# A change to a kernel

A Trainium2 kernel in Tile for eight cores. Each change is traced through the code before it is run; then its result is given, and at the end why.

## The inputs

From the reference program:

~~~python
D_MODEL = 1024
BATCH = 1
SEQ = 1024
DEPTH = 1
HEAD_DIM = 64
NSA_HEADS = 8
NSA_KV_HEADS = 2
SWA_HEADS = 8
SWA_KV_HEADS = 2
CMP_BLOCK = 32
CMP_STRIDE = 16
CMP_HIDDEN = 256
SLC_BLOCK = 64
N_SELECT = 16
NSA_WINDOW = 512
SWA_WINDOW = 128
Q_BLOCK = 128
RMS_EPS = 1e-6
NEG = -1e30
BIG = 1e30
NSA_WIDTH = NSA_HEADS * HEAD_DIM
SWA_WIDTH = SWA_HEADS * HEAD_DIM
KV_NSA = NSA_KV_HEADS * HEAD_DIM
KV_SWA = SWA_KV_HEADS * HEAD_DIM
SPLIT_SIZES = (NSA_WIDTH, 2 * KV_NSA, 2 * KV_NSA, 2 * KV_NSA, 3 * NSA_HEADS, NSA_WIDTH,
               SWA_WIDTH, 2 * KV_SWA, SWA_WIDTH, 2 * D_MODEL)
D_IN = sum(SPLIT_SIZES)
kernel_name = 'hybrid_nsa_swa_sink_gated_block'
_drawn_inputs = setup_float32
def setup_float32(seed: int = 0) -> dict:
    key = jax.random.key(0)
    ks = jax.random.split(key, 20)
    D, L, dh = D_MODEL, DEPTH, HEAD_DIM
    nrm = lambda k, shape, fan: jax.random.normal(k, shape, jnp.float32) * (fan ** -0.5)
    return {
        'x': jax.random.normal(ks[0], (BATCH, SEQ, D), jnp.float32),
        'c': jax.random.normal(ks[1], (BATCH, D), jnp.float32),
        'w_ada': nrm(ks[2], (L, D, 3 * D), D) * 0.5,
        'b_ada': 0.01 * jax.random.normal(ks[3], (L, 3 * D), jnp.float32),
        'g_pre': 1.0 + 0.05 * jax.random.normal(ks[4], (L, D), jnp.float32),
        'g_post': 1.0 + 0.05 * jax.random.normal(ks[5], (L, D), jnp.float32),
        'w_in': nrm(ks[6], (L, D, D_IN), D),
        'pe_cmp_k': 0.02 * jax.random.normal(ks[7], (L, CMP_BLOCK, dh), jnp.float32),
        'pe_cmp_v': 0.02 * jax.random.normal(ks[8], (L, CMP_BLOCK, dh), jnp.float32),
        'w_cmp_k1': nrm(ks[9], (L, CMP_BLOCK * dh, CMP_HIDDEN), CMP_BLOCK * dh),
        'w_cmp_k2': nrm(ks[10], (L, CMP_HIDDEN, dh), CMP_HIDDEN),
        'w_cmp_v1': nrm(ks[11], (L, CMP_BLOCK * dh, CMP_HIDDEN), CMP_BLOCK * dh),
        'w_cmp_v2': nrm(ks[12], (L, CMP_HIDDEN, dh), CMP_HIDDEN),
        'w_o_nsa': nrm(ks[13], (L, NSA_WIDTH, D), NSA_WIDTH),
        'w_o_swa': nrm(ks[14], (L, SWA_WIDTH, D), SWA_WIDTH),
        'w_out': nrm(ks[15], (L, D, D), D),
        'sinks': jax.random.normal(ks[16], (L, SWA_HEADS), jnp.float32),
    }
def setup_float32(seed=0):
    import zlib
    import numpy as np
    out = dict(_drawn_inputs(seed))
    spreads = {}
    factors = {'b_ada': 4.259, 'pe_cmp_k': 64.0, 'pe_cmp_v': 8.0}
    for name, (base, spread) in spreads.items():
        noise = np.random.default_rng([zlib.crc32(name.encode()), seed]).standard_normal(out[name].shape)
        drawn = base * np.exp(spread * noise) if base else spread * noise
        out[name] = __import__('jax').numpy.asarray(drawn.astype(out[name].dtype))
    for name, factor in factors.items():
        out[name] = (out[name] * factor).astype(out[name].dtype)
    return out
def setup_inputs():
    return {k: jnp.asarray(v).astype(jnp.bfloat16) for k, v in setup_float32(0).items()}
~~~

## The kernel

This version passes the check below. Parts that the changes do not touch are left out, as marked.

~~~python
import functools
import ml_dtypes
import numpy as np
import concourse.bass as bass
from concourse import mybir
from concourse.kernels.custom_comms.operand import DstId
from concourse.libnrt import get_dma_mask_from_physical, logical_to_physical_core_id
BF = mybir.dt.bfloat16
F32 = mybir.dt.float32
ACT = mybir.ActivationFunctionType
ALU = mybir.AluOpType
AX = mybir.AxisListType
N = 8
S = 1024
D = 1024
P = 128
DH = 64
NCB = 63
NEG = -1e30
EPS = 1e-6
KA = 100
SINK = 64
def input_shard_spec():
    ax = ("core_a", "core_b", "hbm")
    return {
        "x": (None, "hbm", None),
        "w_cmp_k1": (None, None, ("core_b", "hbm")),
        "w_cmp_v1": (None, None, ("core_b", "hbm")),
    }
def _const_tables():
    i = np.arange(P)
    ident = np.eye(P)
    q, k = i[:, None], i[None, :]
    diag_s = np.where(k > q, NEG, 0.0)
    far_s = np.where(k <= q, NEG, 0.0)
    qpos = np.arange(S)
    end = 16 * np.arange(NCB) + 31
    cm = np.where(qpos[:, None] >= end[None, :], 0.0, NEG)
    cm_s = cm.reshape(8, P, NCB).transpose(1, 0, 2).reshape(P, 8 * NCB)
    ones = np.ones((P, P))
    c1 = np.concatenate([ident, 32.0 * ident, ones, diag_s, far_s, cm_s], 1)
    cm_t = np.full((P, S), NEG)
    cm_t[:NCB] = cm.T
    cm_t[SINK] = 0.0
    return c1.astype(ml_dtypes.bfloat16), cm_t.astype(ml_dtypes.bfloat16)
def _aug_tables():
    t = np.zeros((8, 5, KA - 64, S), np.float64)
    j = np.arange(S)
    end = 16 * np.arange(64) + 31
    for h in range(8):
        sl = 2.0 ** (-(h + 1))
        t[h, 0, 32] = 1.0
        t[h, 0, 33] = 1.0
        t[h, 0, 34] = -sl * (j // 128) * 128
        t[h, 0, 35] = -sl * (j % 128)
        for kind, row in ((1, 0), (2, 1), (3, 3)):
            t[h, kind, row] = 1.0
            t[h, kind, 32] = sl * (j // 128) * 128
            t[h, kind, 33] = sl * (j % 128)
            t[h, kind, 34] = 1.0
            t[h, kind, 35] = 1.0
        t[h, 4, 2, :64] = 1.0
        t[h, 4, 32, :64] = sl * (end // 128) * 128
        t[h, 4, 33, :64] = sl * (end % 128)
        t[h, 4, 34, :64] = 1.0
        t[h, 4, 35, :64] = 1.0
        t[h, 4, 3, SINK] = 1.0
    return t.astype(ml_dtypes.bfloat16)
@functools.cache
def _phys(node, logical):
    return logical_to_physical_core_id(logical, node, trn_type="TRN2")
def _chip(arm):
    r = arm.logical % N
    base = arm.logical - r
    return r, [_phys(arm.node_id_4, base + t) for t in range(N)], int(arm) % 128
def _masks(me, cores, per):
    order = sorted(range(len(cores)), key=lambda t: bin(get_dma_mask_from_physical(me, cores[t])).count("1"))
    taken, out = 0, [0] * len(cores)
    for t in order:
        free = get_dma_mask_from_physical(me, cores[t]) & ~taken
        mine = [e for e in range(16) if free >> e & 1][:per]
        assert len(mine) == per
        out[t] = sum(1 << e for e in mine)
        taken |= out[t]
    return out
def kernel(tc, ins, outs):
# ... lines 87 to 90 left out
    c1_d = nc.inline_tensor(c1_np, name="tab_c1")
    cmt_d = nc.inline_tensor(cmt_np, name="tab_cmt")
    aug_d = nc.inline_tensor(_aug_tables(), name="tab_aug")
    ET = mybir.EngineType
    with tc.sbuf_pool(name="sb", bufs=1) as sb, tc.sbuf_pool(name="wk", bufs=2) as wk, tc.psum_pool(
        name="ps", bufs=6
    ) as psA, tc.psum_pool(name="pso", bufs=2) as psO:
        def T(name, shape, dt=BF):
            return sb.tile(shape, dt, name=name)
        def bank():
            return psA.tile([P, 512], F32, name="bank", tag="bank")
        def tileO():
            return psO.tile([P, 512], F32, name="op", tag="op")
# ... lines 104 to 121 left out
        def row_of(r, ph):
            return (r % 2) * 512 + ph * 256 + (r // 2) * 64
        with tc.collective(replica_groups=[list(range(N))], shared_outs=shared, sems=14) as cc, tc.manual_schedule(
            engines={ET.SP, ET.PE}
        ):
# ... lines 127 to 132 left out
            def transfer(arm, phys, mask, sem, pieces):
                to = DstId(rid=arm.pa.rid, pnc=phys % N)
                return bass.RemoteDMATransfer(
                    dma_engine_mask=mask,
                    pieces=[
                        ([src], [bass.Dst(dst, rid=to.rid, pnc=to.pnc, write_sem=sem.sem)]) for src, dst in pieces
                    ],
                )
            def exchange(build, local=None):
                for arm in tc.SwitchCoreId([ET.Pool], n=512):
                    r, cores, me = _chip(arm)
                    tr = build(arm, r, cores, me)
                    if tr:
                        cc.remote_dma_fused(tr, local_sem=local)
            x_h = T("x_h", [P, 4, D])
            xv = ins["x"][0].rearrange("(t p) d -> p t d", p=P)
            cT = T("cT", [P, 8])
            bT = T("bT", [P, 3])
            gpre = T("gpre", [P, 8])
            epsd = T("epsd", [P, 2], F32)
            nc.vector.memset(epsd[:, 0:1], EPS * D)
            nc.vector.memset(epsd[:, 1:2], EPS)
            warm = T("warm", [P, 1], F32)
            c1 = T("c1", list(c1_np.shape))
            w_ada = T("w_ada", [P, 8, 384])
            wav = ins["w_ada"][0].rearrange("(k p) c -> p k c", p=P)
            nc.sync.dma_start(out=x_h[:, 0:1, :], in_=xv[:, 0:1, :])
            nc.scalar.dma_start(out=c1[:, 0:384], in_=c1_d[:, 0:384])
            nc.scalar.dma_start(out=cT[:], in_=ins["c"][0].rearrange("(k p) -> p k", p=P))
            nc.scalar.activation(out=warm[:], in_=epsd[:, 0:1], func=ACT.Sqrt)
            nc.sync.dma_start(out=x_h[:, 1:2, :], in_=xv[:, 1:2, :])
            nc.sync.dma_start(out=x_h[:, 2:4, :], in_=xv[:, 2:4, :])
            pid = nc.sync.partition_id()
            nc.sync.dma_start(out=w_ada[:, :, 0:256], in_=wav[:, :, bass.ds(pid * 256, 256)])
            nc.sync.dma_start(out=bT[:, 0:2], in_=ins["b_ada"][0, bass.ds(pid * 256, 256)].rearrange("(j p) -> p j", p=P))
            ident = c1[:, 0:128]
            ident32 = c1[:, 128:256]
            ones = c1[:, 256:384]
            diag_s = c1[:, 384:512]
            far_s = c1[:, 512:640]
            cm_s = c1[:, 640 : 640 + 8 * NCB]
            w_sb = T("w_sb", [P, 8, 384])
            ws = T("ws", [P, 8, 384])
            wv = w_in[0].rearrange("(k p) c -> p k c", p=P)
            def wload(c0, n, col):
                nc.sync.dma_start(out=w_sb[:, :, c0 : c0 + n], in_=wv[:, :, bass.ds(col, n)])
            br = pid % 4
            gr = pid // 4
            kcol = 512 + br * 256 + (br // 3) * 1048 + gr * 64
            wload(0, 64, kcol)
            wload(64, 64, kcol + 128)
            nc.sync.dma_start(out=gpre[:], in_=ins["g_pre"][0].rearrange("(k p) -> p k", p=P))
            vsend = T("vsend", [P, 8, 65])
            vc = T("vc", [P, 130])
            negw = T("negw", [P, 8, 68])
            kc = T("kc", [P, P])
            pm = T("pm", [P, 8, 4, 4], F32)
            nc.gpsimd.memset(vsend[:], 1.0)
            nc.gpsimd.memset(negw[:], 0.0)
            nc.gpsimd.memset(vc[:], 0.0)
            nc.gpsimd.memset(vc[0:NCB, 64:65], 1.0)
            nc.gpsimd.memset(vc[SINK : SINK + 1, 129:130], 1.0)
            nc.gpsimd.memset(kc[0:64, :], 0.0)
            nc.gpsimd.memset(hid_mine[:], 0.0)
            nc.gpsimd.memset(gi_mine[:], 2.0)
            nc.gpsimd.memset(pm[:], 1e29)
            nc.gpsimd.memset(pm[:, :, 2, 0], 0.0)
            def norm(i):
                xt = x_h[:, i, :]
                ss = wk.tile([P, 1], F32, name="ss", bufs=4)
                if i % 2 == 0:
                    junk = wk.tile([P, D], BF, name="junk", bufs=1)
                    nc.scalar.activation(out=junk[:], in_=xt, func=ACT.Square, accum_out=ss[:])
                else:
                    junk2 = wk.tile([P, D], BF, name="junk2", bufs=1)
                    nc.vector.scalar_tensor_tensor(
                        out=junk2[:], in0=xt, scalar=1.0, in1=xt, op0=ALU.mult, op1=ALU.mult, accum_out=ss[:]
                    )
                rs = wk.tile([P, 1], F32, name="rs", bufs=4)
                nc.scalar.activation(out=rs[:], in_=ss[:], func=ACT.Sqrt, bias=epsd[:, 0:1])
                nc.vector.reciprocal(out=rs[:], in_=rs[:])
                dg = wk.tile([P, P], BF, name="dg", bufs=4)
                nc.vector.tensor_scalar(out=dg[:], in0=ident32, scalar1=rs[:], scalar2=None, op0=ALU.mult)
                for h in range(2):
                    tp = bank()
                    for k in range(4):
                        kk = 4 * h + k
                        nc.tensor.matmul(tp[:, k * P : (k + 1) * P], lhsT=x_h[:, i, kk * P : (kk + 1) * P], rhs=dg[:], start=True, stop=True)
                    dst = xn_mine[:, i, 4 * h : 4 * h + 4, :].rearrange("p k r -> p (k r)")
                    if h:
                        nc.scalar.copy(out=dst, in_=tp[:])
                    else:
                        nc.vector.tensor_copy(out=dst, in_=tp[:])
                def send_xn(arm, r, cores, me):
                    pair = [cores[r], cores[r ^ 1]]
                    m = _masks(me, pair, 8)
                    src = xn_mine[:, i].rearrange("p k s -> p (k s)")
                    dst = xn_all[:, (r % 2) * 4 + i].rearrange("p k s -> p (k s)")
                    return [transfer(arm, pair[t], m[t], e0, [(src, dst)]) for t in range(2)]
# ... lines 232 to 235 left out
            for _ in range(10):
                nc.tensor.matmul(idle[:], lhsT=wm0[:, 0:P], rhs=wm0[:], start=True, stop=True)
            norm(0)
            norm(1)
            mps = bank()
            for j in range(2):
                for k in range(8):
                    nc.tensor.matmul(
                        mps[:, j : j + 1], lhsT=w_ada[:, k, j * P : (j + 1) * P], rhs=cT[:, k : k + 1], start=k == 0, stop=k == 7
                    )
            nc.vector.tensor_tensor(out=mod_mine[:], in0=mps[:, 0:2], in1=bT[:, 0:2], op=ALU.add)
            def send_mod(arm, r, cores, me):
                m = _masks(me, cores, 2)
                return [transfer(arm, cores[t], m[t], e1, [(mod_mine[:], mod_all[:, r, :])]) for t in range(N)]
# ... lines 250 to 253 left out
            for _ in range(5):
                nc.tensor.matmul(idle[:], lhsT=ident, rhs=x_h[:, 0, 0:512], start=True, stop=True)
            nc.scalar.activation(out=warm[:], in_=xn_mine[:, 3, 7, 0:1], func=ACT.Tanh)
            nc.vector.tensor_copy(out=w_sb[:, 0, 128:130], in_=xn_mine[:, 3, 3, 126:128])
# ... lines 258 to 260 left out
            wg = T("wg", [P, 8, 24])
            nc.sync.dma_start(out=wg[:], in_=wv[:, :, 1280:1304])
            pe = T("pe", [32, 128])
            nc.sync.dma_start(out=pe[:, 0:64], in_=ins["pe_cmp_k"][0])
            nc.sync.dma_start(out=pe[:, 64:128], in_=ins["pe_cmp_v"][0])
            w1 = T("w1", [P, 32, 64])
            for kv, name in enumerate(("w_cmp_k1", "w_cmp_v1")):
                nc.sync.dma_start(
                    out=w1[64 * kv : 64 * kv + 64], in_=ins[name][0].rearrange("(t d) c -> d t c", t=32)
                )
            cc.wait_inc(e1, 16, acquire=[mod_all[:]])
            mod = mod_all[:].rearrange("p r j -> p (r j)")
            amul = T("amul", [P, 8], F32)
            nc.vector.scalar_tensor_tensor(out=amul[:], in0=mod[:, 8:16], scalar=1.0, in1=gpre[:], op0=ALU.add, op1=ALU.mult)
            hT = T("hT", [P, 8, P])
            pid_p = nc.gpsimd.partition_id()
            xn_halves = xn_mine[:].rearrange("p (f t) k (h r) -> p f t k h r", f=2, h=2)
            for k in range(8):
                nc.gpsimd.tensor_scalar(
                    out=hT[:, k, :].rearrange("p (f r) -> p f r", f=2),
                    in0=xn_halves[:, :, bass.ds(pid_p // 4, 1), k, bass.ds((pid_p // 2) % 2, 1), :].rearrange(
# ... lines 282 to 285 left out
                    op0=ALU.mult,
                    op1=ALU.add,
                )
            shf = T("shf", [P, 8])
# ... lines 290 to 297 left out
            def bias(j):
                for k in range(8):
                    nc.tensor.matmul(
                        bps[:, j : j + 1], lhsT=w_sb[:, k, j * P : (j + 1) * P], rhs=shf[:, k : k + 1], start=k == 0, stop=k == 7
                    )
            bias(0)
            idle = bank()
            for _ in range(5):
                nc.tensor.matmul(idle[:], lhsT=ident, rhs=x_h[:, 0, 0:512], start=True, stop=True)
            nc.vector.tensor_copy(out=bc[:, 0:1], in_=bps[:, 0:1])
            for k in range(8):
                nc.scalar.mul(out=ws[:, k, 128:256], in_=w_sb[:, k, 128:256], mul=amul[:, k : k + 1])
            cc.wait_inc(e0, 64, acquire=[xn_all[:]])
            def proj(j, h, between=None):
                ps = bank()
                for k in range(8):
                    if k == 4 and between:
                        between()
                    nc.tensor.matmul(
                        ps[:], lhsT=ws[:, k, j * P : (j + 1) * P], rhs=xn_all[:, 4 * h : 4 * h + 4, k, :], start=k == 0, stop=k == 7
                    )
                return ps
            kvT = T("kvT", [P, S])
            def values_of(h):
                vps = psO.tile([P, 4, 64], BF, name="vps", tag="op")
                for t in range(4):
                    nc.tensor.transpose(vps[:, t, :], kvT[64:128, (4 * h + t) * P : (4 * h + t + 1) * P], c1[64:128, 64:128])
                nc.vector.tensor_copy(out=vsend[:, 4 * h : 4 * h + 4, 0:64], in_=vps[:])
                def send_kv(arm, r, cores, me):
                    mates = cores[r - r % 4 : r - r % 4 + 4]
                    m = _masks(me, mates, 4)
                    b = r % 4
                    hs = slice(h * 512, (h + 1) * 512)
                    if b == 0:
                        pieces = [(kvT[:, hs], kraw[:, hs])]
                    else:
                        n = "swb"[b - 1]
                        vs = slice(4 * h, 4 * h + 4)
                        pieces = [
                            (kvT[0:64, hs], ka[n][0:64, hs]),
# ... lines 338 to 341 left out
            def kv_out(h, ps):
                m = h * 512 + (256 if h else 512)
                nc.vector.tensor_scalar(
                    out=kvT[:, h * 512 : m], in0=ps[:, 0 : m - h * 512], scalar1=bc[:, 0:1], scalar2=None, op0=ALU.add
                )
                if h:
                    nc.scalar.activation(out=kvT[:, m : m + 256], in_=ps[:, 256:512], func=ACT.Identity, bias=bc[:, 0:1])
# ... lines 349 to 355 left out
            def hidden(col, n, rhs):
                for t in range(32):
                    for kv in range(2):
                        pr = slice(64 * kv, 64 * kv + 64)
                        nc.tensor.matmul(hps[pr, col : col + n], lhsT=w1[pr, t, :], rhs=rhs(pr, t), start=t == 0, stop=t == 31)
            def positions():
                pps = psO.tile([P, 32], BF, name="pps", tag="op")
                nc.tensor.transpose(pps[:], pe[:], c1[0:32, 0:32])
                nc.vector.tensor_copy(out=peT[:], in_=pps[:])
                hidden(64, 1, lambda pr, t: peT[pr, t : t + 1])
                nc.vector.tensor_copy(out=hb[:, 0:1], in_=hps[:, 64:65])
                nc.vector.tensor_scalar(out=hb[:, 1:2], in0=hps[:, 64:65], scalar1=0.5, scalar2=None, op0=ALU.mult)
            q2 = T("q2", [P, 2, S])
            qa, qb = q2[:, 0, :], q2[:, 1, :]
            for h in range(2):
                hs = slice(h * 512, (h + 1) * 512)
                ps = proj(1, h, None if h else lambda: values_of(1))
                if h == 0:
                    positions()
                nc.vector.tensor_scalar(
                    out=qa[0:64, hs], in0=ps[0:64, :], scalar1=0.125, scalar2=bc[0:64, 3:4], op0=ALU.mult, op1=ALU.add
                )
                nc.scalar.activation(out=qb[0:64, hs], in_=ps[64:128, :], func=ACT.Identity, scale=0.125, bias=bc[64:128, 3:4])
            zs = T("zs", [P, S])
            def z_half(h, between=None):
                ps = proj(2, h, between)
                thz = wk.tile([P, 512], BF, name="thz", bufs=1)
                zl = wk.tile([P, 512], BF, name="zl", bufs=1)
                nc.scalar.activation(out=thz[:], in_=ps[:], func=ACT.Tanh, scale=0.5, bias=bc[:, 4:5])
                nc.scalar.activation(out=zl[:], in_=ps[:], func=ACT.Identity, bias=bc[:, 2:3])
                zh = zs[:, h * 512 : (h + 1) * 512]
                nc.gpsimd.tensor_tensor(out=zh, in0=thz[:], in1=zl[:], op=ALU.mult)
                nc.gpsimd.tensor_tensor(out=zh, in0=zh, in1=zl[:], op=ALU.add)
            wb = {"s": (ka["s"], va["s"], qa), "w": (ka["w"], va["w"], qa), "b": (ka["b"], va["b"], qb)}
            def blocks(b, i):
                lo = {"s": 0, "w": max(0, i - 4), "b": max(0, i - 1)}[b]
                far = {"s": -1, "w": i - 4, "b": i - 1}[b]
                return [(j, "diag" if j == i else "far" if j == far else "") for j in range(lo, i + 1)]
            def row_max_unit(i, unit):
                qs = slice(i * P, (i + 1) * P)
                ps = bank()
                segs = []
                for u, (b, j, m, part) in enumerate(unit):
                    if segs and segs[-1][0] == b:
                        segs[-1][2] += 1
                        segs[-1][4].append(m)
                    else:
                        segs.append([b, u, 1, j, [m], part])
                for b, u0, n, j0, ms, _ in segs:
                    kt, _, qt = wb[b]
                    masked = [(u, m) for u, m in enumerate(ms) if m]
                    nc.tensor.matmul(
                        ps[:, u0 * P : (u0 + n) * P], lhsT=qt[0:KA, qs], rhs=kt[0:KA, j0 * P : (j0 + n) * P], start=True, stop=not masked
                    )
                    for x, (u, m) in enumerate(masked):
                        nc.tensor.matmul(
                            ps[:, (u0 + u) * P : (u0 + u + 1) * P],
                            lhsT=ident,
                            rhs=diag_s if m == "diag" else far_s,
                            start=False,
                            stop=x == len(masked) - 1,
                        )
                for b, u0, n, _, _, part in segs:
                    nc.vector.tensor_reduce(
                        out=pm[:, i, "swcb".index(b), part : part + 1], in_=ps[:, u0 * P : (u0 + n) * P], axis=AX.X, op=ALU.max, negate=True
                    )
            def row_max_units(i):
                blk = [("b", j, m, 0) for j, m in blocks("b", i)]
                for b in "ws":
                    bl = blocks(b, i)
                    if b == "s" and len(blk) % 4 and len(bl) > 4 - len(blk) % 4 and len(bl) <= 4:
                        blk += [None] * (4 - len(blk) % 4)
                    base = len(blk)
                    parts = [(base + u) // 4 for u in range(len(bl))]
                    for u, (j, m) in enumerate(bl):
                        blk.append((b, j, m, parts[u] - parts[0]))
                res = []
                for u in range(0, len(blk), 4):
                    res.append([x for x in blk[u : u + 4] if x])
                return res
            def put_max(i):
                nc.vector.tensor_reduce(out=negw[:, i, 64:68], in_=pm[:, i], axis=AX.X, op=ALU.min)
                ps = bank()
                nc.tensor.matmul(ps[0:68, 0:128], lhsT=negw[:, i, :], rhs=ident, start=True, stop=True)
                nc.scalar.copy(out=q2[64:68, :, i * P : (i + 1) * P], in_=ps[64:68, 0:128].unsqueeze(1).to_broadcast([4, 2, P]))
            def scores(unit):
                ps = bank()
                for u, (i, b, j, m, _, _) in enumerate(unit):
                    qs = slice(i * P, (i + 1) * P)
                    c = slice(u * P, (u + 1) * P)
                    if b == "c":
                        nc.tensor.matmul(ps[:, c], lhsT=ident, rhs=cmt[:, qs], start=True, stop=False)
                        nc.tensor.matmul(ps[:, c], lhsT=kc[0:KA, :], rhs=qa[0:KA, qs], start=False, stop=True)
                    else:
                        kt, _, qt = wb[b]
                        nc.tensor.matmul(ps[:, c], lhsT=kt[0:KA, j * P : (j + 1) * P], rhs=qt[0:KA, qs], start=True, stop=True)
                w = len(unit) * P
                pt = wk.tile([P, 512], BF, name="pt", bufs=6)
                nc.scalar.activation(out=pt[:, :w], in_=ps[:, :w], func=ACT.Exp)
                for u, (i, b, j, m, _, _) in enumerate(unit):
                    c = slice(u * P, (u + 1) * P)
                    if m == "diag":
                        nc.gpsimd.affine_select(
                            out=pt[:, c], in_=pt[:, c], pattern=[[1, P]], base=0, channel_multiplier=-1, compare_op=ALU.is_ge, fill=0.0
                        )
                    elif m == "far":
                        nc.gpsimd.affine_select(
                            out=pt[:, c], in_=pt[:, c], pattern=[[-1, P]], base=-1, channel_multiplier=1, compare_op=ALU.is_ge, fill=0.0
                        )
                return pt
            ops = {}
            ons = {}
            def values(unit, pt):
                for u, (i, b, j, m, first, last) in enumerate(unit):
                    if i not in ops:
                        ops[i] = tileO()
                    op = ops[i]
                    lhsT = pt[:, u * P : (u + 1) * P]
                    if b == "c":
                        nc.tensor.matmul(op[:, 65:130], lhsT=lhsT, rhs=vc[:, 65:130], start=False, stop=True)
                        nc.tensor.matmul(op[:, 0:65], lhsT=lhsT, rhs=vc[:, 0:65], start=True, stop=True)
                        finish_a(i)
                    else:
                        o0 = {"b": 65, "w": 130, "s": 195}[b]
                        nc.tensor.matmul(
                            op[:, o0 : o0 + 65], lhsT=lhsT, rhs=wb[b][1][:, j, :], start=first, stop=last and b != "b"
                        )
            def finish_a(i):
                o4 = ops[i][:, 0:260].rearrange("p (b c) -> p b c", c=65)
                sm = wk.tile([P, 4], F32, name="sm")
                nc.vector.scalar_tensor_tensor(
                    out=sm[:], in0=o4[:, :, 64], scalar=1e-30, in1=gi[:, i, :], op0=ALU.max, op1=ALU.mult
                )
                rc = wk.tile([P, 4], F32, name="rc")
                nc.vector.reciprocal(out=rc[:], in_=sm[:])
                on = ons[i] = wk.tile([P, 4, 64], BF, name="on")
                nc.vector.tensor_tensor(
                    out=on[:], in0=o4[:, :, 0:64], in1=rc[:].unsqueeze(2).to_broadcast([P, 4, 64]), op=ALU.mult
                )
            ogT = T("ogT", [P, S])
            def finish_b(i):
                qs = slice(i * P, (i + 1) * P)
                on = ons.pop(i)
                ops.pop(i)
                tp = bank()[:, 0:128]
                nc.tensor.matmul(tp[64:128, :], lhsT=on[:, 1, :], rhs=ident, start=True, stop=True)
                for n, b in enumerate((0, 2, 3)):
                    nc.tensor.matmul(tp[0:64, :], lhsT=on[:, b, :], rhs=ident, start=n == 0, stop=n == 2)
                nc.vector.tensor_tensor(out=ogT[:, qs], in0=tp, in1=zs[:, qs], op=ALU.mult)
            def merge(g):
                ps = bank()
                for c in range(4):
                    for k in range(8):
                        nc.tensor.matmul(
                            ps[:, c * P : (c + 1) * P],
                            lhsT=wm[:, k, (4 * g + c) * P : (4 * g + c + 1) * P],
                            rhs=hT[:, k, :],
                            start=k == 0,
                            stop=k == 7,
                        )
                nc.scalar.activation(out=mt_all[:, g].rearrange("p c r -> p (c r)"), in_=ps[:], func=ACT.Tanh, scale=0.5)
            mt_all = T("mt_all", [P, 4, 4, P])
            def gate_row():
# ... lines 519 to 522 left out
                for k in range(4):
                    for h in range(2):
                        nc.tensor.matmul(
                            ps[64 * h : 64 * h + 64, k * P : (k + 1) * P],
                            lhsT=gp[:, 4 * h + k : 4 * h + k + 1].to_broadcast([P, 64]),
                            rhs=ident,
                            start=True,
                            stop=True,
                        )
                nc.scalar.copy(out=grow[:], in_=ps[:])
            def row_max(i):
                for u in row_max_units(i):
                    row_max_unit(i, u)
            gpost = T("gpost", [P, 8])
            def aug(dst, kind, n):
                nc.sync.dma_start(out=dst, in_=aug_d[bass.ds(pid, 1), kind, :, :n].rearrange("o r c -> (o r) c"))
            nc.vector.tensor_copy(out=qa[64:KA, 0:2], in_=vsend[64:KA, 7, 62:64])
            nc.vector.tensor_copy(out=w_sb[:, 0, 256:258], in_=vsend[:, 7, 62:64])
            nc.vector.tensor_copy(out=w_sb[:, 0, 320:322], in_=vsend[:, 7, 62:64])
            nc.vector.tensor_copy(out=w_ada[:, 0, 256:258], in_=vsend[:, 7, 62:64])
            sink = T("sink", [P, 1])
            nc.sync.dma_start(out=sink[:], in_=ins["sinks"][0:1, bass.ds(pid, 1)].broadcast_to([P, 1]))
            aug(qa[64:KA], 0, S)
            aug(qb[64:KA], 0, S)
            aug(ka["s"][64:KA], 1, S)
            aug(ka["w"][64:KA], 2, S)
            aug(ka["b"][64:KA], 3, S)
            nc.sync.dma_start(out=c1[:, 384:], in_=c1_d[:, 384:])
            nc.sync.dma_start(out=w_ada[:, :, 256:384], in_=wav[:, :, bass.ds(pid * 128 + 2048, 128)])
            nc.sync.dma_start(out=bT[:, 2:3], in_=ins["b_ada"][0, bass.ds(pid * 128 + 2048, 128)].rearrange("(j p) -> p j", p=P))
            wload(256, 64, pid * 64 + 1304)
            wload(320, 64, pid * 64 + 2584)
            aug(kc[64:KA], 4, P)
            w2 = T("w2", [P, 2, 2, 64])
            nc.sync.dma_start(out=w2[:, 0], in_=ins["w_cmp_k2"][0].rearrange("(c p) d -> p c d", p=P))
            nc.sync.dma_start(out=w2[:, 1], in_=ins["w_cmp_v2"][0].rearrange("(c p) d -> p c d", p=P))
            cmt = T("cmt", [P, S])
            nc.sync.dma_start(out=cmt[:], in_=cmt_d[:, :])
            nc.sync.dma_start(out=gpost[:], in_=ins["g_post"][0].rearrange("(k p) -> p k", p=P))
            nc.sync.dma_start(out=kc[96:97, SINK : SINK + 1], in_=ins["sinks"][0:1, bass.ds(pid, 1)])
            xres = T("xres", [P, 2, 512])
            gps = bank()
            for k in range(8):
                nc.tensor.matmul(gps[:, 0:24], lhsT=hT[:, k, :], rhs=wg[:, k, :], start=k == 0, stop=k == 7)
            gx = T("gx", [P, 24], F32)
            nc.scalar.activation(out=gx[:], in_=gps[:, 0:24], func=ACT.Tanh, scale=0.5)
            nc.vector.tensor_scalar(out=gx[:], in0=gx[:], scalar1=0.25, scalar2=0.25, op0=ALU.mult, op1=ALU.add)
            nc.vector.tensor_scalar(out=gx[:], in0=gx[:], scalar1=1e-30, scalar2=None, op0=ALU.max)
            for c, j in ((0, 0), (2, 2), (3, 1)):
                nc.vector.reciprocal(out=gi_mine[:, :, c], in_=gx[:, 8 * j : 8 * j + 8])
            def send_branch(arm, r, cores, me):
                m = _masks(me, cores, 2)
                res = []
                for t in range(N):
                    pieces = []
                    for ph in range(2):
                        r0 = row_of(r, ph)
                        pieces.append((gi_mine[64 * ph : 64 * ph + 64, t, :], gi[r0 % P : r0 % P + 64, r0 // P, :]))
                    res.append(transfer(arm, cores[t], m[t], eb, pieces))
                return res
            exchange(send_branch, loc)
            grow = T("grow", [P, 512])
            def gate_send():
                mps = bank()
                for k in range(8):
                    nc.tensor.matmul(mps[:, 0:1], lhsT=w_ada[:, k, 256:384], rhs=cT[:, k : k + 1], start=k == 0, stop=k == 7)
                nc.vector.tensor_tensor(out=gate_mine[:], in0=mps[:, 0:1], in1=bT[:, 2:3], op=ALU.add)
                def send_gate(arm, r, cores, me):
                    m = _masks(me, cores, 2)
                    return [transfer(arm, cores[t], m[t], eg, [(gate_mine[:], gate_all[:, r, :])]) for t in range(N)]
                exchange(send_gate, loc)
            nsink = T("nsink", [P, 1], F32)
            nc.vector.tensor_scalar(out=nsink[:], in0=sink[:], scalar1=-1.0, scalar2=None, op0=ALU.mult)
            nc.vector.tensor_scalar(out=pm[:, :, 3, 3], in0=pm[:, :, 3, 3], scalar1=nsink[:], scalar2=None, op0=ALU.min)
            cc.wait_inc(e2, 32, acquire=[kraw[:]] + [ka[b][0:64, :] for b in ka] + [va[b][:] for b in va])
            kr = kraw[:].rearrange("p (b t) -> p b t", t=16)
            hidden(0, NCB, lambda pr, t: kr[pr, t // 16 : t // 16 + NCB, t % 16])
            hth = T("hth", [P, 64], F32)
            hsb = T("hsb", [P, 64], F32)
            nc.scalar.activation(out=hth[:, 0:NCB], in_=hps[:, 0:NCB], func=ACT.Tanh, scale=0.5, bias=hb[:, 1:2])
            nc.vector.tensor_scalar(out=hsb[:, 0:NCB], in0=hps[:, 0:NCB], scalar1=hb[:, 0:1], scalar2=None, op0=ALU.add)
            nc.vector.scalar_tensor_tensor(
                out=hid_mine[:, 0:NCB], in0=hth[:, 0:NCB], scalar=1.0, in1=hsb[:, 0:NCB], op0=ALU.add, op1=ALU.mult
            )
            def send_hid(arm, r, cores, me):
                mates = cores[r - r % 4 : r - r % 4 + 4]
                m = _masks(me, mates, 4)
                b = r % 4
                pieces = [
                    (hid_mine[64 * v : 64 * v + 64], hid[64 * (b % 2) : 64 * (b % 2) + 64, b // 2, 64 * v : 64 * v + 64])
                    for v in range(2)
                ]
                return [transfer(arm, mates[t], m[t], e5, pieces) for t in range(4)]
            exchange(send_hid, loc)
            gate_send()
            cc.wait_inc(
                loc,
                16 * 10,
                acquire_for_writing=[xn_mine[:], mod_mine[:], kvT[:], vsend[:], gate_mine[:], hid_mine[:], gi_mine[:]],
                block_collective=True,
            )
            wm = T("wm", [P, 8, 2 * D])
# ... lines 625 to 630 left out
            for h in range(2):
                nc.sync.dma_start(out=wm[:, :, h * D : (h + 1) * D], in_=wv[:, :, 3096 + h * D : 3096 + (h + 1) * D])
            nc.sync.dma_start(out=woa[:], in_=ins["w_o_nsa"][0].rearrange("(k p) d -> p k d", p=P))
            nc.sync.dma_start(out=wob[:], in_=ins["w_o_swa"][0].rearrange("(k p) d -> p k d", p=P))
            for h in range(2):
                nc.sync.dma_start(
                    out=xres[64 * h : 64 * h + 64],
                    in_=xg[bass.ds(pid // 2, 1), :, :, h * 512 : (h + 1) * 512].rearrange("o p f c -> (o p) f c"),
                )
            nc.sync.dma_start(out=wout[:], in_=ins["w_out"][0].rearrange("(k p) d -> p k d", p=P))
            def finish_cmp():
                cc.wait_inc(e5, 16, acquire=[hid[:]])
                kcp = bank()
                for c in range(2):
                    nc.tensor.matmul(kcp[0:64, 0:NCB], lhsT=w2[:, 0, c, :], rhs=hid[:, c, 0:NCB], start=c == 0, stop=c == 1)
                for c in range(2):
                    nc.tensor.matmul(kcp[0:NCB, 64:128], lhsT=hid[:, c, 64 : 64 + NCB], rhs=w2[:, 1, c, :], start=c == 0, stop=c == 1)
                nc.vector.tensor_scalar(out=kc[0:64, :NCB], in0=kcp[0:64, 0:NCB], scalar1=0.5, scalar2=None, op0=ALU.mult)
                nc.scalar.mul(out=vc[0:NCB, 0:64], in_=kcp[0:NCB, 64:128], mul=0.5)
            def max_cmp():
                cps = bank()
                nc.tensor.matmul(cps[:, 0 : 8 * NCB], lhsT=ident, rhs=cm_s, start=True, stop=False)
                for t in range(8):
                    nc.tensor.matmul(
                        cps[:, t * NCB : (t + 1) * NCB], lhsT=qa[0:KA, t * P : (t + 1) * P], rhs=kc[0:KA, 0:NCB], start=False, stop=t == 7
                    )
                nc.vector.tensor_reduce(
                    out=pm[:, :, 2, 0], in_=cps[:, 0 : 8 * NCB].rearrange("p (t c) -> p t c", t=8), axis=AX.X, op=ALU.max, negate=True
                )
            row_max(0)
# ... lines 661 to 676 left out
            def output_u(ph):
                cc.wait_inc(e3[ph], 16, acquire=[rec_a[:, ph], rec_b[:, ph]])
                for h in range(2):
# ... lines 680 to 691 left out
                    for n, src in enumerate((ya, yb)):
                        t = wk.tile([P, 4, 64], BF, name=f"t{n}")
                        t12.append(t)
                        nc.vector.scalar_tensor_tensor(
# ... lines 696 to 698 left out
                            in1=src[:, 0:256].rearrange("p (c r) -> p c r", c=4),
                            op0=ALU.add,
                            op1=ALU.mult,
                        )
                    nc.vector.tensor_tensor(out=us[ph][:, 4 * h : 4 * h + 4, :], in0=t12[0][:], in1=t12[1][:], op=ALU.add)
            def output_y(ph, between=None):
                yo = [bank() for _ in range(2)]
                for kk in range(2):
                    if kk and between:
                        between()
                    for n in range(2):
# ... lines 710 to 719 left out
                for n in range(2):
                    jk = wk.tile([P, 256], BF, name="jk")
                    nc.scalar.activation(out=jk[:], in_=yo[n][:, 0:256], func=ACT.Square, scale=0.5, accum_out=yss[:, ph, n : n + 1])
                for n in range(2):
                    if n == 1:
                        stats(ph)
                    nc.vector.tensor_tensor(out=yg[:, ph, n, :], in0=yo[n][:, 0:256], in1=grow[:, n * 256 : (n + 1) * 256], op=ALU.mult)
            def stats(ph):
                nc.vector.tensor_tensor(out=ysum[:, ph : ph + 1], in0=yss[:, ph, 0:1], in1=yss[:, ph, 1:2], op=ALU.add)
                for h in range(2):
                    nc.vector.tensor_scalar(
                        out=yb0[64 * h : 64 * h + 64, ph : ph + 1],
                        in0=ysum[64 - 64 * h : 128 - 64 * h, ph : ph + 1],
                        scalar1=4.0 / D,
                        scalar2=4.0 * EPS,
                        op0=ALU.mult,
                        op1=ALU.add,
                    )
            def output_fin(ph):
                nc.scalar.activation(out=yrs[:, ph : ph + 1], in_=ysum[:, ph : ph + 1], func=ACT.Sqrt, bias=yb0[:, ph : ph + 1], scale=4.0 / D)
                nc.vector.reciprocal(out=yrs[:, ph : ph + 1], in_=yrs[:, ph : ph + 1])
                for n in range(2):
                    sl = slice(n * 256, (n + 1) * 256)
                    nc.vector.scalar_tensor_tensor(
                        out=fin[:, ph, n, :], in0=yg[:, ph, n, :], scalar=yrs[:, ph : ph + 1], in1=xres[:, ph, sl], op0=ALU.mult, op1=ALU.add
                    )
                    def send_out(arm, r, cores, me):
                        m = _masks(me, [cores[0]], 8)[0]
                        return [transfer(arm, cores[0], m, e4[2 * ph + n], [(fin[:, ph, n, :], rec_o[:, ph, r, sl])])]
                    exchange(send_out, loc4)
            def store(ph):
                rows = out[0].rearrange("(e f g p) c -> f p g e c", e=2, f=2, g=4)[ph]
                for arm in tc.SwitchCoreId([ET.Pool, ET.SP, ET.Activation], n=512):
                    r, cores, me = _chip(arm)
                    if r == 0:
                        for n in range(2):
                            sl = slice(n * 256, (n + 1) * 256)
                            cc.wait_inc(e4[2 * ph + n], 64, acquire=[rec_o[:, ph, :, sl]])
                            for h, eng in enumerate((nc.sync, nc.scalar)):
                                c0 = h * 512 + n * 256
                                for e in range(2):
# ... lines 761 to 764 left out
            def send_o(ph):
                def build(arm, r, cores, me):
                    m = _masks(me, cores, 2)
                    pr = slice(64 * (r % 2), 64 * (r % 2) + 64)
                    res = []
                    for t in range(N):
                        rows = slice(row_of(t, ph), row_of(t, ph) + 64)
                        pieces = [(ogT[0:64, rows], rec_a[pr, ph, r // 2, :]), (ogT[64:128, rows], rec_b[pr, ph, r // 2, :])]
                        res.append(transfer(arm, cores[t], m[t], e3[ph], pieces))
                    return res
                exchange(build)
            SEQ = [0, 4, 1, 5, 2, 6, 3, 7]
            POS = {i: n for n, i in enumerate(SEQ)}
            AHEAD = 2
            LAG = 2
# ... lines 780 to 782 left out
            def drain(keep):
                while len(pending) > keep:
                    unit, pt = pending.pop(0)
                    for x in [x for x in due if due[x] <= step or any(POS[x] == POS[y[0]] - 2 for y in unit)]:
                        del due[x]
                        finish_b(x)
                        if POS[x] == 3:
                            send_o(0)
                    values(unit, pt)
                    for x in unit:
                        if x[1] == "c":
                            due[x[0]] = step + 2
            for pos, i in enumerate(SEQ):
                blk = [(SEQ[pos - 1], "c", 0, "", True, True)] if pos > 1 and pos != 4 else []
                for b in "wsb":
                    bl = blocks(b, i)
# ... lines 799 to 844 left out
            store(1)
            cc.wait_inc(loc4, 32, acquire_for_writing=[fin[:]], block_collective=True)
~~~

## The check

Each version is built for the chip and then run in the instruction-level simulator with its race detector on. The run must end, and the outputs must be finite and agree with the reference within bounds. A version can fail by a data race, a semaphore race, a deadlock, NaN or inf, wrong values, a read of memory that it has not written, or a refusal by the build. The simulator fills memory that was never written with NaN and refuses most reads of bytes that still belong to an earlier tile. Tile gives a tile its slot at its first write; tiles of one tag take their slots in the order in which the code first writes them, while other ready work may be reordered; a deadlock over slots is found when the kernel is built.

## Change 1, to the kernel above

~~~diff
--- before.py
+++ after.py
@@ -38,7 +38,8 @@
     cm = np.where(qpos[:, None] >= end[None, :], 0.0, NEG)
     cm_s = cm.reshape(8, P, NCB).transpose(1, 0, 2).reshape(P, 8 * NCB)
     ones = np.ones((P, P))
-    c1 = np.concatenate([ident, 32.0 * ident, ones, diag_s, far_s, cm_s], 1)
+    run = np.concatenate([far_s, np.zeros((P, 3 * P)), diag_s], 1)
+    c1 = np.concatenate([ident, 32.0 * ident, ones, run, far_s, diag_s, cm_s], 1)
     cm_t = np.full((P, S), NEG)
     cm_t[:NCB] = cm.T
     cm_t[SINK] = 0.0
@@ -168,9 +169,9 @@
             ident = c1[:, 0:128]
             ident32 = c1[:, 128:256]
             ones = c1[:, 256:384]
-            diag_s = c1[:, 384:512]
-            far_s = c1[:, 512:640]
-            cm_s = c1[:, 640 : 640 + 8 * NCB]
+            run_s = c1[:, 384:1024]
+            pair_s = c1[:, 1024:1280]
+            cm_s = c1[:, 1280 : 1280 + 8 * NCB]
             w_sb = T("w_sb", [P, 8, 384])
             ws = T("ws", [P, 8, 384])
             wv = w_in[0].rearrange("(k p) c -> p k c", p=P)
@@ -401,24 +402,28 @@
                         segs[-1][4].append(m)
                     else:
                         segs.append([b, u, 1, j, [m], part])
-                for b, u0, n, j0, ms, _ in segs:
+                for b, u0, n, j0, ms, part in segs:
                     kt, _, qt = wb[b]
-                    masked = [(u, m) for u, m in enumerate(ms) if m]
-                    nc.tensor.matmul(
-                        ps[:, u0 * P : (u0 + n) * P], lhsT=qt[0:KA, qs], rhs=kt[0:KA, j0 * P : (j0 + n) * P], start=True, stop=not masked
-                    )
-                    for x, (u, m) in enumerate(masked):
-                        nc.tensor.matmul(
-                            ps[:, (u0 + u) * P : (u0 + u + 1) * P],
-                            lhsT=ident,
-                            rhs=diag_s if m == "diag" else far_s,
-                            start=False,
-                            stop=x == len(masked) - 1,
+                    c = slice(u0 * P, (u0 + n) * P)
+                    nc.tensor.matmul(ps[:, c], lhsT=qt[0:KA, qs], rhs=kt[0:KA, j0 * P : (j0 + n) * P], start=True, stop=True)
+                for b, u0, n, j0, ms, part in segs:
+                    c = slice(u0 * P, (u0 + n) * P)
+                    res = pm[:, i, "swcb".index(b), part : part + 1]
+                    if any(ms):
+                        m0 = (j0 - i + 1 if b == "b" else j0 - i + 4) * P
+                        nc.vector.tensor_tensor_reduce(
+                            out=rmj[:, 0 : n * P],
+                            in0=ps[:, c],
+                            in1=(pair_s if b == "b" else run_s)[:, m0 : m0 + n * P],
+                            scale=-1.0,
+                            scalar=1e29,
+                            op0=ALU.add,
+                            op1=ALU.min,
+                            accum_out=res,
                         )
-                for b, u0, n, _, _, part in segs:
-                    nc.vector.tensor_reduce(
-                        out=pm[:, i, "swcb".index(b), part : part + 1], in_=ps[:, u0 * P : (u0 + n) * P], axis=AX.X, op=ALU.max, negate=True
-                    )
+                    else:
+                        nc.vector.tensor_reduce(out=res, in_=ps[:, c], axis=AX.X, op=ALU.max, negate=True)
+            rmj = T("rmj", [P, 512])
             def row_max_units(i):
                 blk = [("b", j, m, 0) for j, m in blocks("b", i)]
                 for b in "ws":
@@ -444,8 +449,9 @@
                     qs = slice(i * P, (i + 1) * P)
                     c = slice(u * P, (u + 1) * P)
                     if b == "c":
-                        nc.tensor.matmul(ps[:, c], lhsT=ident, rhs=cmt[:, qs], start=True, stop=False)
-                        nc.tensor.matmul(ps[:, c], lhsT=kc[0:KA, :], rhs=qa[0:KA, qs], start=False, stop=True)
+                        if i == 0:
+                            nc.tensor.matmul(ps[:, c], lhsT=ident, rhs=cmt[:, qs], start=True, stop=False)
+                        nc.tensor.matmul(ps[:, c], lhsT=kc[0:KA, :], rhs=qa[0:KA, qs], start=i > 0, stop=True)
                     else:
                         kt, _, qt = wb[b]
                         nc.tensor.matmul(ps[:, c], lhsT=kt[0:KA, j * P : (j + 1) * P], rhs=qt[0:KA, qs], start=True, stop=True)
@@ -454,6 +460,16 @@
                 nc.scalar.activation(out=pt[:, :w], in_=ps[:, :w], func=ACT.Exp)
                 for u, (i, b, j, m, _, _) in enumerate(unit):
                     c = slice(u * P, (u + 1) * P)
+                    if b == "c" and i > 0:
+                        nc.gpsimd.affine_select(
+                            out=pt[0:64, c],
+                            in_=pt[0:64, c],
+                            pattern=[[1, P]],
+                            base=i * P - 31,
+                            channel_multiplier=-16,
+                            compare_op=ALU.is_ge,
+                            fill=0.0,
+                        )
                     if m == "diag":
                         nc.gpsimd.affine_select(
                             out=pt[:, c], in_=pt[:, c], pattern=[[1, P]], base=0, channel_multiplier=-1, compare_op=ALU.is_ge, fill=0.0
@@ -556,8 +572,8 @@
             w2 = T("w2", [P, 2, 2, 64])
             nc.sync.dma_start(out=w2[:, 0], in_=ins["w_cmp_k2"][0].rearrange("(c p) d -> p c d", p=P))
             nc.sync.dma_start(out=w2[:, 1], in_=ins["w_cmp_v2"][0].rearrange("(c p) d -> p c d", p=P))
-            cmt = T("cmt", [P, S])
-            nc.sync.dma_start(out=cmt[:], in_=cmt_d[:, :])
+            cmt = T("cmt", [P, P])
+            nc.sync.dma_start(out=cmt[:], in_=cmt_d[:, 0:P])
             nc.sync.dma_start(out=gpost[:], in_=ins["g_post"][0].rearrange("(k p) -> p k", p=P))
             nc.sync.dma_start(out=kc[96:97, SINK : SINK + 1], in_=ins["sinks"][0:1, bass.ds(pid, 1)])
             xres = T("xres", [P, 2, 512])
~~~

### Trace

1. Hunks in order.
 - `_const_tables`: adds `run` (far, three zero blocks, diag) and lays out `c1` as ident, 32·ident, ones, run, far, diag, cm_s.
 - Slices: `run_s` 384:1024, `pair_s` 1024:1280, `cm_s` 1280:1784.
 - `row_max_unit`: the mask matmuls go. Segments with a mask use `tensor_tensor_reduce` into `pm`, with new scratch `rmj` [P,512]; the rest keep `tensor_reduce`.
 - `scores`, matmuls: for "c", the `cmt` matmul stays only for `i == 0`; otherwise the `kc` matmul has `start=True`.
 - `scores`, after Exp: a Pool `affine_select` on `pt[0:64, c]` for "c" with `i > 0`.
 - `cmt` shrinks to [P,P], loaded from `cmt_d[:, 0:P]`.

2. Table layout. Widths are 384 + 640 + 256 + 504 = 1784, and the slices meet these edges. `c1 = T("c1", list(c1_np.shape))` follows the array, and `c1_d[:, 384:]` loads everything past the early part. All new names lie in bytes written by that DMA, which Tile orders before their readers. Growth is 1280 bytes for `c1` and 1024 for `rmj`, less 1792 for `cmt`: 512 bytes net per partition. The total cannot be formed.

3. Does the mask index pick the right blocks?
 - "b", i=0: j0=0, `m0` = 1·P, the diag half of `pair_s`.
 - "b", i=4: j0=3, `m0` = 0, n=2: far then diag.
 - "w", i=0: `m0` = 4·P, diag.
 - "w", i=7: blocks 3..7, where j=3 maps to far and j=7 to diag; a split segment starts at its own j0, so its index remains right.
 - "s": only j=i is masked, and a segment holds at most four blocks, so j0 ≥ i-3 and `m0` ≥ P. The far block is never touched, and the end is at most 5·P = 640.

 Indices hold at first, middle and last trips.

4. Is the reduction the same number? Read as written, it adds the mask, scales by -1, and takes the minimum with start 1e29, giving -max(score + mask). An all-masked row now gives 1e29 where it gave 1e30; `pm` starts at 1e29 and `put_max` takes a minimum, so the surviving value is unchanged. A valid key in another block wins anyway. The accumulator goes to `pm`, F32; `rmj` is a bf16 scratch, the same pattern as `junk2` with `accum_out=ss`. -1e30 is finite in bf16.

5. Operands: `in0` is PSUM and `in1` is SBUF. The Trainium skill's PSUM page allows at most one PSUM tensor input for a VectorE instruction, and this has one. `out` is SBUF. The exact scaling order inside the instruction is not stated by the Trainium skill; add, then -1, then min is the consistent reading.

6. PSUM in `row_max_unit`. Segments occupy disjoint columns of one bank, each with one complete matmul, `start=True, stop=True`. A later start clears only written bits, not data, and no segment accumulates any more, so no partial sum is lost. The reductions come after all matmuls, with Tile's dependencies between PE and VectorE. `rmj` is rewritten by successive VectorE instructions and read by nobody; `rmj = T(...)` runs before the first `row_max(0)` call.

7. `cmt` readers: `cmt[:, qs]` runs only for i=0, where qs is 0:128. The narrowed tile covers it. No other printed reader exists.

8. Rows of `pt` without the mask, for i > 0. Partitions 65..127: `kc[0:64]` is zeroed by memset and aug kind 4 has zeros there, so the score is 0 and Exp gives 1. Those rows of `vc` are zero, so they add nothing. Partition 64 is the sink: aug row 3 is one, row 96 holds the sink, and `vc` has its one only in column 129. Unchanged.

9. Does the select keep the right elements in partitions 0..63? The condition is i·128 - 31 + q - 16k ≥ 0, that is position ≥ 16k+31, which is `end`. At i=1, q=0: k ≤ 6 stays (127 ≤ 128). At i=7, q=127: k=62 needs 1023 and stays; k=63 needs 1039 and never stays. As selection the result is exact.

10. What does Exp produce before that selection? Formerly future keys had -1e30 added first. Now the score is q·k + sl·(end - position) - max. Core 0 has `sl = 2.0 ** (-(h + 1))` = 0.5. At i=1, q=0, k=62: 0.5·(1023 - 128) = 447.5, plus a modest dot product, less the row maximum. Column 63 has zero content but its aug entries are set (`:64`), so it gets 0.5·(1039 - 128) = 455.5.

11. Could the row maximum cancel that? `pm` takes only causally allowed entries: `cm_s` still masks `max_cmp`, so row 66 of `qa` carries a maximum over valid compressed keys, whose slope term is at most 0. The drawn weights give scores of ordinary size, so a maximum near 360 is not to be expected. The fp32 limit of Exp is near 88.7. `nc.scalar.activation(out=pt[:, :w], in_=ps[:, :w], func=ACT.Exp)` thus writes inf into `pt` on core 0 at i=1. Head 1 reaches 0.25·895 = 224, which overflows as well.

12. Did diagonal blocks already do this? They are selected after Exp too, but there the excess distance is at most 127, giving 0.5·127 = 63.5: finite for ordinary content. The compressed block spans the whole sequence, so that bound does not carry over. The kept `if i == 0` case avoids a different overflow, the 1e29 maximum of rows with no compressed key, and does nothing for i ≥ 1.

13. Does the inf survive? `affine_select` fills 0.0 at every such position, and the values matmul reads `pt` after it. If the select is a true choice, the outputs remain finite; if it works by multiplication, inf·0 is NaN. The Trainium skill does not say. Either way inf is present in `pt` between two instructions, and a finite check on intermediate results meets it.

14. Pool neighbours: the new select and any diag or far select in the same unit work on different columns, and each reads and writes its own partitions. Tile orders Exp, select and matmul. `pt` has six slots, unchanged. No wait or semaphore was removed.

15. Lines 661-676 and 799-844, left out, may hold other calls, and are not guessed at. Weighing: masks, indices, space and ordering close. The one open fault is the overflow in Exp for compressed keys far in the future, certain on the steep heads at i=1 and most later blocks. It should be reported as inf on the way, unless only outputs are inspected, in which case the fill of 0.0 likely cleans it. The forecast is a non-finite value first met in `pt`.

Verdict before the run: it produces NaN or inf (chance of passing: 36 in 100).

### Result

The version produced NaN or inf.

~~~text
concourse.bass_interp.WorkerFailure: Worker process crashed during simulation: 1 (exit code 1), 2 (exit code 1), 3 (exit code 1)
Worker 1 raised bass_rust.NonfiniteError: dt.float32@bank_5954_set:[[512, 128], [1, 512]]_acted has 2388 nonfinite elements, 3.643798828125%
(The other workers' errors are in this exception's `raised`, and on stderr.)
~~~

## Trying a fix

Steps 10 and 11 found this. The message's `bank_5954_set` with `_acted` is the result of Exp on one [128, 512] score bank; 2388 of its 65536 elements, 3.64 per cent, are nonfinite on worker 1. A repair must bound future compressed scores before Exp.

~~~diff
--- before.py
+++ after.py
@@ -456,4 +456,8 @@
                         kt, _, qt = wb[b]
                         nc.tensor.matmul(ps[:, c], lhsT=kt[0:KA, j * P : (j + 1) * P], rhs=qt[0:KA, qs], start=True, stop=True)
+                for u, (i, b, j, m, _, _) in enumerate(unit):
+                    if b == "c" and i > 0:
+                        c = slice(u * P, (u + 1) * P)
+                        nc.vector.tensor_scalar(out=ps[0:64, c], in0=ps[0:64, c], scalar1=80.0, scalar2=None, op0=ALU.min)
                 w = len(unit) * P
                 pt = wk.tile([P, 512], BF, name="pt", bufs=6)
~~~

A score capped at 80 gives about 5.5e34, finite in fp32 and bf16, and the select then replaces it by 0.0. Permitted scores lie near or below zero after the maximum is subtracted, so the cap leaves them alone. No tile is added, and Tile orders matmul, cap and Exp. What remains open is the scaling order of `tensor_tensor_reduce`, which the first fault may have hidden as wrong values. Chance of passing: 77 in 100.

The patched version passed the check.

The run confirms the cause: with future compressed scores capped before Exp, the message is gone and the outputs agree; the patched version was not run on a chip. It removes the overflow and keeps every part of the change. As far as the code shows, it changes no output, since the select replaces the capped keys in any case: the cap serves the check of the activation's result. It gives up a direct step from matmul to Exp: a VectorE instruction on PSUM now stands between them. The printed code shows no other place to mend: `i == 0` keeps its mask before Exp.

## Why change 1 failed

The deciding rule comes from the message: an activation result is tested for finiteness at once, though a later instruction discards it. Before the change the `cmt` matmul protected the Exp line, adding −1e30 to future keys so that Exp gave 0.

On a chip only the checker objects, as far as the code shows: the select puts 0.0 over every future key before the values matmul reads `pt` (not run).

The trace in hindsight. Step 11 decided it, on step 10's arithmetic, and both hold.

The result settles step 15's doubt whether only outputs are inspected: an activation result is. Step 12's diagonal blocks are still selected after Exp in the patched version without a cap, and its pass leaves them clear for these inputs.

Step 15 forecast the value as first met in `pt`; the message names instead the fp32 result of the activation on its score bank, while `pt` is bf16. Step 11's "a maximum near 360 is not to be expected" was a guess about the data, which the result supports. Step 5's scaling order was a reading; the patched version keeps that instruction and its outputs agree. The select's bounds in step 9 passed with it.

To carry over. When a causal mask moves from before Exp to a select after it, compute the largest unmasked exponent, position bias included, against a row maximum taken over permitted keys only. A bound that holds within one diagonal block does not carry over to keys spanning the whole sequence.
